# A change to a kernel

A Trainium2 kernel in raw Bass. Each change is traced through the code before it is run; then its result is given, and at the end why.

## The inputs

From the reference program:

~~~python
D_MODEL = 2048
BATCH = 1
SEQ = 512
DEPTH = 1
DEC_BATCH = 8
DEC_SEQ = 1
PAST_LEN = 256
PAGE_SIZE = 128
HEAD_DIM = 64
N_HEADS = 16
D_ATTN = N_HEADS * HEAD_DIM
D_CONV = D_MODEL - D_ATTN
CONV_W = 3
DIL_STEPS = 128
DILATIONS = (1, 4, 16)
WINDOWS = tuple(DIL_STEPS * d for d in DILATIONS)
W_MAX = max(WINDOWS)
N_BUCKETS = 32
MAX_EXACT = N_BUCKETS // 2
MAX_DIST = W_MAX
D_FF = ((8 * D_MODEL + 2) // 3 + 255) // 256 * 256
D_PLE = 256
EPS = 1e-6
SPLITS = [D_ATTN, 2 * D_ATTN, 3 * D_ATTN, 3 * D_ATTN + D_CONV, 3 * D_ATTN + 2 * D_CONV]
D_IN = 3 * D_ATTN + 3 * D_CONV
kernel_name = "hymba_dilated_swa_shortconv_step"
_drawn_inputs = setup_inputs
def setup_inputs(seed: int = 0) -> dict:
    key = jax.random.key(seed)
    ks = jax.random.split(key, 24)
    f32 = jnp.float32
    nrm = lambda k, shape, s=1.0: jax.random.normal(k, shape, f32) * s
    gain = lambda k, shape: 1.0 + 0.05 * jax.random.normal(k, shape, f32)
    L_buf = min(W_MAX, PAST_LEN)
    return {
        "x_prompt": nrm(ks[0], (BATCH, SEQ, D_MODEL)),
        "x_sample": nrm(ks[1], (DEC_BATCH, DEC_SEQ, D_MODEL)),
        "p_prompt": nrm(ks[2], (DEPTH, BATCH, SEQ, D_PLE)),
        "p_sample": nrm(ks[3], (DEPTH, DEC_BATCH, DEC_SEQ, D_PLE)),
        "cache_k": nrm(ks[4], (DEPTH, DEC_BATCH, L_buf, N_HEADS, HEAD_DIM)),
        "cache_v": nrm(ks[5], (DEPTH, DEC_BATCH, L_buf, N_HEADS, HEAD_DIM)),
        "state_conv": nrm(ks[6], (DEPTH, DEC_BATCH, CONV_W - 1, D_CONV)),
        "rel_bias": nrm(ks[7], (N_BUCKETS, N_HEADS), 0.5),
        "g_mix": gain(ks[8], (DEPTH, D_MODEL)),
        "w_in": nrm(ks[9], (DEPTH, D_MODEL, D_IN), D_MODEL ** -0.5),
        "q_norm": gain(ks[10], (DEPTH, HEAD_DIM)),
        "k_norm": gain(ks[11], (DEPTH, HEAD_DIM)),
        "conv_w": nrm(ks[12], (DEPTH, CONV_W, D_CONV), CONV_W ** -0.5),
        "g_attn_out": gain(ks[13], (DEPTH, D_ATTN)),
        "g_conv_out": gain(ks[14], (DEPTH, D_CONV)),
        "w_out": nrm(ks[15], (DEPTH, D_ATTN + D_CONV, D_MODEL), (D_ATTN + D_CONV) ** -0.5),
        "g_ffn": gain(ks[16], (DEPTH, D_MODEL)),
        "w_gate": nrm(ks[17], (DEPTH, D_MODEL, D_FF), D_MODEL ** -0.5),
        "w_up": nrm(ks[18], (DEPTH, D_MODEL, D_FF), D_MODEL ** -0.5),
        "w_down": nrm(ks[19], (DEPTH, D_FF, D_MODEL), D_FF ** -0.5),
        "g_ple": gain(ks[20], (DEPTH, D_MODEL)),
        "w_ple_gate": nrm(ks[21], (DEPTH, D_MODEL, D_MODEL), D_MODEL ** -0.5),
        "w_ple_proj": nrm(ks[22], (DEPTH, D_PLE, D_MODEL), D_PLE ** -0.5),
    }
def setup_inputs(seed=0):
    import zlib
    import numpy as np
    out = dict(_drawn_inputs(seed))
    spreads = {}
    factors = {'g_ple': 21.502}
    for name, (base, spread) in spreads.items():
        noise = np.random.default_rng([zlib.crc32(name.encode()), seed]).standard_normal(out[name].shape)
        drawn = base * np.exp(spread * noise) if base else spread * noise
        out[name] = __import__('jax').numpy.asarray(drawn.astype(out[name].dtype))
    for name, factor in factors.items():
        out[name] = (out[name] * factor).astype(out[name].dtype)
    return out
~~~

## The kernel

This version passes the check below. Parts that the changes do not touch are left out, as marked.

~~~python
from contextlib import ExitStack
import numpy as np
import concourse.bass as bass
from concourse import mybir
F32 = mybir.dt.float32
F32R = mybir.dt.float32r
ALU = mybir.AluOpType
ACT = mybir.ActivationFunctionType
X = mybir.AxisListType.X
P = 128
D_MODEL, SEQ, DEC, PAST = 2048, 512, 8, 256
HEADS, HD = 16, 64
# ... lines 13 to 19 left out
T = SEQ + DEC
HALF = T // 2
KT = D_MODEL // P
KA = D_ATTN // P
KC = D_CONV // P
QB = SEQ // P
# ... lines 26 to 28 left out
KP2 = KT // 2
EARLY = KP2 // 2
FT = D_FF // P
PAIRS = FT
TURN = 4
PASS = (4, 6, 6, 6)
PASSES = len(PASS)
PASS_K0 = [sum(PASS[:c]) for c in range(PASSES)]
GROUPS = KP2 * PASSES
DEEP = 5
WIDE = 6 * P
KCACHE = PAST // P
KP = D_PLE // P
BIAS_W = 640
# ... lines 43 to 48 left out
U_G = U_ATTN + KT
G_UNITS = 7 * PAIRS
U_D = U_G + G_UNITS
D_UNITS = 7 * GROUPS
U_PLE = U_D + D_UNITS
PT = 4
PLE_AHEAD = (D_UNITS - 3, D_UNITS - 2, D_UNITS - 1)
U_GATE = U_PLE + KT // PT
# ... lines 57 to 76 left out
KIND_AT = (0, 2, 1, 5, 3, 4, 6)
PART_OF = (0, 3, 1, 4, 5, 6, 2)
BEGINS = (0, 2, 5)
DOWN_UNITS = [(0, 0)] + [(g + (kind == 0), kind) for g in range(GROUPS) for kind in (1, 5, 2, 3, 0, 4, 6)
                         if g + (kind == 0) < GROUPS]
DOWN_AT = {unit: U_D + k for k, unit in enumerate(DOWN_UNITS)}
FIRST_AHEAD = {3: (0,), 4: (1, 2), 5: (3,), 6: (4,)}
SLOTS = (
    {kind: ((PART_OF[kind], 7, 4),) for kind in range(7)},
    {0: ((28, 1, 6),), 1: ((34, 1, 6),), 5: ((40, 1, 6),), 2: ((46, 1, 6),), 3: ((52, 1, 4), (56, 1, 2)),
     4: ((58, 1, 2), (0, 7, 4)), 6: ((3, 7, 4), (6, 7, 2))},
    {0: ((1, 7, 4), (20, 7, 2)), 1: ((4, 7, 4), (2, 7, 2)), 5: ((5, 7, 4), (16, 7, 2)), 2: ((28, 1, 6),),
     3: ((34, 1, 6),), 4: ((40, 1, 6),), 6: ((46, 1, 6),)},
    {0: ((52, 1, 4), (6, 7, 2)), 1: ((56, 1, 4), (0, 7, 2)), 5: ((3, 7, 4), (14, 7, 2)), 2: ((1, 7, 4), (20, 7, 2)),
# ... lines 91 to 102 stand in the diff
    large = MAX_EXACT + (np.log(n.astype(np.float32) / MAX_EXACT)
                         / np.float32(np.log(MAX_DIST / MAX_EXACT)) * (BUCKETS - MAX_EXACT)).astype(np.int32)
    bucket = np.where(dist < MAX_EXACT, dist, np.minimum(large, BUCKETS - 1))
    count = sum(((dist >= 0) & (dist % d == 0) & (dist <= d * DIL_STEPS)).astype(int) for d in DILATIONS)
    table = np.zeros((BUCKETS + 1, BIAS_W), np.float32)
    for x in range(BIAS_W):
# ... lines 109 to 114 left out
class Span:
    def __init__(self, first, per=0, turn=0):
        assert first % HILO == 0 and per % HILO == 0
        self.first, self.per, self.turn = first, per, turn
    def count(self, u):
        return self.turn * self.per + (self.first + u + 1)
    def landed(self, u):
        first = self.first - G_UNITS - D_UNITS if self.first >= U_D else self.first
        return self.turn * (16 * self.per // RAW) + 16 * ((first + u) // RAW + 1)
def build(nc, cache_k, cache_v, state_conv, rel_bias, w_in, w_out, w_ple_gate, w_gate, w_up, w_down,
          w_ple_proj, x_tiles, p_tiles, old_state, gains, table,
          y_tiles, k_tiles, v_tiles, u_tail, old_passed):
    bias_dram = nc.dram_tensor("bias_dram", (HEADS, BIAS_W), F32, kind="Internal").ap()
    skew_dram = nc.dram_tensor("skew_dram", (HEADS, P, SEQ), F32, kind="Internal").ap()
    row_dram = nc.dram_tensor("row_dram", (KA, DEC, 2, ROW_W), F32, kind="Internal").ap()
    h_dram = nc.dram_tensor("h_dram", (P, KT, T), F32, kind="Internal").ap()
    f_dram = nc.dram_tensor("f_dram", (P, 14, FT // 2, HALF), F32, kind="Internal").ap()
    ctx = ExitStack()
    def sem(name):
        return ctx.enter_context(nc.semaphore(name))
# ... lines 135 to 169 left out
    k_hi2 = sb("k_hi2", [P, 2, SEQ], F32R, mix)
    k_lo2 = sb("k_lo2", [P, 2, SEQ], F32R, mix)
    q_both1 = sb("q_both1", [P, SEQ], F32R, mix)
    v_both = sb("v_both", [P, QB, 2, P], F32R, mix)
    o_low = sb("o_low", [P, SEQ], scope=mix)
    u_t = sb("u_t", [P, 2 + T], scope=mix)
    skew = sb("skew", [P, 2, SEQ], scope=mix)
    prob = sb("prob", [P, 2, SEQ], scope=mix)
# ... lines 178 to 236 left out
    q_both = (sb("q_both0", [P, SEQ], F32R, early), q_both1)
# ... lines 238 to 255 left out
    down_11, down_21, down_12 = (flat[:, n * WIDE:(n + 1) * WIDE] for n in range(3))
# ... lines 257 to 259 left out
    def down_source(g, kind):
        return (down_11, down_b, down_12, down_a, down_22(g), down_a, down_b)[kind][:, 0:PASS[g // KP2] * P]
# ... lines 262 to 271 left out
    def slots(first, step, n):
        if step == 7:
            return tuple(half[:, first // 7:first // 7 + n, first % 7, :] for half in (xa_hi, xa_lo))
        if first >= 56:
            return tuple(slots_t[:, half, first - 56:first - 56 + n, :] for half in range(2))
        first -= 28
        low = (xb_lo_q if first < 12 else xb_lo_t).rearrange("p a b h -> p (a b) h")
        at = first if first < 12 else first - 12
        return (xb_hi.rearrange("p a b h -> p (a b) h")[:, first:first + n, :], low[:, at:at + n, :])
    def part_slots(c, kind):
        return [slots(first + i * step, step, 1) for first, step, n in SLOTS[c][kind] for i in range(n)]
# ... lines 283 to 289 left out
        return p_split[:, t, :, :]
    def part_hi(p, first, last):
        return (xa_hi if p < EARLY else xb_hi)[:, p % EARLY, first:last, :]
    def part_lo(p, first, last):
# ... lines 294 to 299 stand in the diff
    def bank(at):
        return acc[:, at[0], at[1], 0:HALF]
    def pair_of(tile):
        return tile.rearrange("p n (h t) -> p n h t", h=2)
    def first_ple(m):
        return (spare_low, acc_of(0), spare, acc_of(1))[m]
    def banks_of(parity, first=False):
# ... lines 307 to 320 left out
    s_wlo = sem("weights_split")
    s_unit = sem("unit_multiplied")
# ... lines 323 to 330 left out
    d_bias, d_skew, d_rows = sem("bias_stored"), sem("skew_stored"), sem("row_bias_stored")
# ... lines 332 to 345 left out
    l_kc, l_vc, l_row = sem("cached_k_landed"), sem("cached_v_landed"), sem("row_bias_landed")
    s_qb, s_mul, s_key, s_str, s_row, s_sexp, s_pc, s_spv, s_out = (
        sem("q_spread"), sem("keys_times_q"), sem("key_scores"), sem("samples_transposed"),
# ... lines 349 to 355 stand in the diff
    s_wv = sem("cached_values_times_prob")
    s_nsum, s_nroot, s_ninv = sem("norm_summed"), sem("norm_root"), sem("norm_rstd")
    l_res = [sem(f"residual_landed{i}") for i in range(2)]
# ... lines 359 to 362 left out
    d_h = [sem(f"h_stored{g}") for g in range(4)]
    d_fhi, d_flo = sem("hidden_hi_stored"), [sem(f"hidden_lo_stored{i}") for i in range(2)]
    l_part = [sem(f"hidden_part_landed{kind}") for kind in range(7)]
    d_acc = sem("residual_added")
    s_psq, s_pacc = sem("ple_pair_squared"), sem("ple_squares_added")
    l_11, l_21, l_12 = sem("block11_landed"), sem("block21_landed"), sem("block12_landed")
# ... lines 369 to 373 left out
    s_sum, s_sc = sem("blocks_added"), sem("pair_scaled")
# ... lines 375 to 388 left out
    def _(sp):
        def load(at, u, w, k0, nk, tile, width=P):
            if not (at.first + u < RAW):
                sp.wait_ge(s_wlo, at.count(u) - RAW)
                sp.sem_inc(s_freed, 1)
            sp.dma_start(wraw[:, u % RAW, 0:nk * width],
                         w[bass.ds(tile, 1), :, k0 * width:(k0 + nk) * width].squeeze(0)).then_inc(landed[u % RAW], 16)
        def load_x(g):
            sp.dma_start(hid[:, g * XP:(g + 1) * XP, :], x_tiles[:, g * XP:(g + 1) * XP, :]).then_inc(l_x[g], 16)
        def pair(at, j, first=False):
            for n, kind in enumerate(KINDS):
# ... lines 400 to 407 left out
        pair(FIRST, 0, first=True)
        with sp.Fori(0, KA - 1) as a:
            pair(Span(PAIR_UNITS, PAIR_UNITS, a), a + 1)
        for part, m0 in enumerate((KT // 2, 0)):
            with sp.Fori(0, 2) as i:
                at = Span(U_CONV + part * KT // 2, 4, i)
                for b in range(4):
                    load(at, b, w_out, KA, KC, i * 4 + (m0 + b))
        with sp.Fori(0, KT // 4) as i:
# ... lines 417 to 419 left out
        def block(to, w, row, parity, tile, landed_at):
            sp.dma_start(to, w[bass.ds(tile + row, 1), :, parity * UNIT:(parity + 1) * UNIT].squeeze(0)
                         ).then_inc(landed_at, 16)
        def block_pair(i, first=False, last=False):
            for e, w in enumerate((w_gate, w_up)):
                fresh = first and e == 0
                if not fresh:
                    sp.wait_ge(s_sum, i * 8 + (4 * e - 3))
                    sp.sem_inc(s_freed, 1)
                block(block_11, w, 0, 0, i * 2, l_11)
                if fresh:
                    block(block_21, w, 1, 0, i * 2, l_21)
                    block(block_22(0), w, 1, 1, i * 2, l_22[0])
                else:
                    sp.wait_ge(s_sum, i * 8 + (4 * e - 1))
                    sp.sem_inc(s_freed, 1)
                block(block_12, w, 0, 1, i * 2, l_12)
                if not fresh:
                    sp.wait_ge(s_sum, i * 8 + 4 * e)
                    sp.sem_inc(s_freed, 1)
                    block(block_21, w, 1, 0, i * 2, l_21)
                if last and e == 1:
                    continue
                if not fresh:
                    sp.wait_ge(s_wlo, i * 14 + (U_G + 7 * e - 1))
                    sp.sem_inc(s_freed, 1)
# ... lines 446 to 449 left out
        sp.wait_ge(s_o, 2 * KA)
        sp.wait_ge(s_out, 4 * KA)
        block_pair(0, first=True)
        with sp.Fori(1, PAIRS // 2 - 1) as i:
            block_pair(i)
        block_pair(PAIRS // 2 - 1, last=True)
        def down_block(g, to, row, parity, landed_at):
# ... lines 457 to 498 stand in the diff
            at = Span(U_GATE, 4, i)
            for b in range(2):
                load(at, 2 * b, w_ple_gate, 0, KU, i * 2 + b)
                load(at, 2 * b + 1, w_ple_gate, KU, KU, i * 2 + b)
        for h in range(2):
            sp.wait_ge(s_hy, h + 1)
            sp.dma_start(y_tiles[:, KT - 1, h * HALF:(h + 1) * HALF], hid2(KT - 1)[:, h * HALF:(h + 1) * HALF]
                         ).then_inc(d_last, 16)
    @block.tensor
    def _(pe):
        mm = nc.tensor.matmul
        def unit(at, u, operand, tiles, slot, first, last, ready=None, between=None, n0=0, signal=True, to=None):
            pe.wait_ge(s_wlo, at.count(u))
            to = acc_of(slot) if to is None else to
            for n, kt in enumerate(tiles):
# ... lines 514 to 520 left out
                begin, end = first and n == 0, last and n == len(tiles) - 1
# ... lines 522 to 527 left out
            if signal:
                done.then_inc(s_unit, 1)
# ... lines 530 to 533 left out
        def column_sums(tile):
            for b in range(QB):
                mm(aux[:, BANK_D, b:b + 1], tile[:, b * P:(b + 1) * P], ones[:, 0:1], start=True, stop=True)
            return mm(aux[0:DEC, BANK_D, QB:QB + 1], tile[:, SEQ:T], ones[:, 0:1], start=True, stop=True)
# ... lines 538 to 708 left out
        def first_products(at):
            to = banks_of(0, True)
            for u in range(4):
                pe.wait_ge(s_wlo, at.count(u))
# ... lines 713 to 724 left out
            done.then_inc(s_unit, 1)
# ... lines 726 to 728 left out
            for p in range(EARLY, KP2):
                pe.wait_ge(s_xp, p + 1)
                if p == KP2 - 1:
                    triple(to[1], 1, 1, p, True).then_inc(s_unit, 1)
                done = triple(to[2], 2, 2, p, True)
                if p == KP2 - 1:
                    done.then_inc(s_unit, 1)
                done = triple(to[3], 3, 3, p, True)
            done.then_inc(s_unit, 1)
        def gate_up(at, it, r, fresh=False):
# ... lines 739 to 743 left out
            for u in range(4 if first else 0, 7):
                w = 7 * r + u
                pe.wait_ge(s_wlo, at.count(w))
# ... lines 747 to 766 left out
                done.then_inc(s_unit, 1)
# ... lines 768 to 775 left out
        for g, kind in DOWN_UNITS:
            n, c, w = PAIRS + g, g // KP2, DOWN_AT[g, kind]
            pe.wait_ge(s_wlo, w + 1)
            if g % KP2 == 0:
                pe.wait_ge(l_part[kind], PARTS_LANDED[c][kind])
# ... lines 781 to 801 left out
            done.then_inc(s_unit, 1)
        at = Span(U_PLE)
        for i in range(KT // PT):
            pe.wait_ge(s_wlo, at.count(i))
            for n in range(PT):
# ... lines 807 to 809 left out
                if m == 1:
                    pe.wait_ge(s_0b, PAIRS + GROUPS - 1)
                    pe.wait_ge(s_1a, PAIRS + GROUPS - 1)
                if m == 2:
                    pe.wait_ge(s_0b, PAIRS + GROUPS)
                    pe.wait_ge(s_1a, PAIRS + GROUPS)
                    pe.wait_ge(s_11, PAIRS + GROUPS)
# ... lines 817 to 825 left out
                done.then_inc(s_unit if n == PT - 1 else s_pm, 1)
# ... lines 827 to 847 left out
        pe.wait_ge(s_wlo, at.count(3))
        for h in range(2):
            out, side = acc_of(1)[:, h, :], slice(h * HALF, (h + 1) * HALF)
            for part in range(2):
                for n in range(KU):
# ... lines 853 to 855 left out
                    done = products(out, w_h, w_l, x[:, 0, side], x[:, 1, side], part == 0 and n == 0,
                                    part == 1 and n == KU - 1)
            done.then_inc(s_half, 1)
    @block.scalar
    def _(act):
        on = nc.scalar.activation
        def split(at, u, width=UNIT):
            act.wait_ge(landed[u % RAW], at.landed(u))
            if not (at.first + u < HILO):
                act.wait_ge(s_unit, at.count(u) - HILO)
# ... lines 866 to 890 left out
        def q_hi(j):
            act.wait_ge(s_qk, 2 * j + 2)
            on(q_both[0][0:HD, :], q_t[0:HD, 0:SEQ], ACT.Copy)
            on(q_both[1][HD:P, :], q_t[HD:P, 0:SEQ], ACT.Copy).then_inc(s_qkhi, 1)
        def heads(j, a, g, last):
            if g == 7:
                if a is not None:
                    act.wait_ge(s_ssq, 2 * j)
                act.wait_ge(s_read, 6 * j + 3)
                if a is None:
                    act.wait_ge(s_vkq, 3)
                on(sq[:, :], k_t[:, :], ACT.Square).then_inc(s_sq, 1)
            if g == 8:
                act.wait_ge(s_ssq, 2 * j + 1)
                if a is not None:
# ... lines 906 to 910 left out
                if a is not None:
                    act.wait_ge(s_score, 8 * a + 8)
                for e in range(2):
                    rows = slice(e * HD, (e + 1) * HD)
                    done = on(k_hi2[rows, e, :], k_t[rows, 0:SEQ], ACT.Copy)
                done.then_inc(s_qkhi, 1)
                for e in range(2):
                    rows = slice((1 - e) * HD, (2 - e) * HD)
                    done = on(k_hi2[rows, e, :], k_t[e * HD:(e + 1) * HD, 0:SEQ], ACT.Copy)
# ... lines 920 to 923 left out
            if g == 10:
                act.wait_ge(s_nat, j + 1)
                if a is not None:
# ... lines 927 to 933 left out
                if not last:
                    q_hi(j)
        def pair(at, j, a, last=False):
            for g in range(PAIR_UNITS):
                split(at, g + HILO)
                if a is None and g < 4:
                    for t in X_SQUARES[g]:
                        square_x(t)
                if a is None and g == 5:
                    act.wait_ge(s_nsum, N_X)
# ... lines 944 to 949 stand in the diff
                if last and g == 10:
                    act.wait_ge(s_unit, U_CONV - 1)
                    for c in range(KC - 1):
# ... lines 953 to 972 left out
        on(bias_sb.rearrange("h (a w) -> h a w", a=2), aux[0:HEADS, BANK_S:BANK_D + 1, 0:BIAS_W // 2], ACT.Copy
# ... lines 974 to 979 left out
        with act.Fori(0, KA - 2) as a:
            pair(Span(PAIR_UNITS, PAIR_UNITS, a), a + 1, a)
        pair(Span((KA - 1) * PAIR_UNITS), KA - 1, KA - 2, last=True)
# ... lines 983 to 1005 left out
        def block_hi(at, it, r, v):
            w = 7 * r + v
            nn = it * 4 + r
            if v == 0:
                act.wait_ge(l_11, nn * 16 + 16)
                source = block_11
            elif v == 1:
                act.wait_ge(l_12, nn * 16 + 16)
# ... lines 1014 to 1017 left out
            else:
                act.wait_ge(s_sum, it * 16 + (4 * r + {2: 2, 3: 1, 4: 4, 6: 3}[v]))
                source = sum_2 if v in (2, 6) else sum_1
            act.wait_ge(s_unit, at.count(w) - HILO)
# ... lines 1022 to 1057 left out
        act.wait_ge(s_unit, U_G)
# ... lines 1059 to 1071 left out
        def gate_up(at, it, r, fresh=False, last=False):
# ... lines 1073 to 1078 left out
            for u in range(7):
                w = 7 * r + u
                if u in (0, 2, 3, 6) and not (first and u > 0):
                    act.wait_ge(s_unit, at.count(w))
# ... lines 1083 to 1109 left out
                if r % 2 == 1 and u == 2:
                    act.wait_ge(s_sc, n)
                    if fresh and r == 1:
                        act.wait_ge(d_h[3], 16)
# ... lines 1114 to 1121 left out
        def hidden_hi(i, source, first=False):
            act.wait_ge(s_f, i * 2 + 2)
            if not first:
                act.wait_ge(d_fhi, i * 16)
# ... lines 1126 to 1130 left out
        def down_hi_of(k):
            g, kind = DOWN_UNITS[k]
            n = PAIRS + g
            if kind == 0:
                act.wait_ge(l_11, 16 * (n + 1))
            elif kind == 2:
                act.wait_ge(l_12, 16 * (n + 1))
            elif kind == 4:
                act.wait_ge(l_22[n % 2], 16 * (n // 2 + 1))
            else:
                act.wait_ge(s_sum, 4 * n + {5: 1, 1: 2, 6: 3, 3: 4}[kind])
            act.wait_ge(s_unit, U_D + k - DEEP + 1 if k >= DEEP else U_D - 7 + (4, 5, 5, 6, 7)[k])
# ... lines 1143 to 1147 left out
        def ple_square(q):
# ... lines 1149 to 1151 left out
            if q == 1:
                act.wait_ge(s_unit, DOWN_AT[(PASSES - 1) * KP2 - 1, 6] + 1)
# ... lines 1154 to 1156 left out
        def split_ple(u):
            act.wait_ge(landed[u % RAW], Span(U_PLE).landed(u))
            act.wait_ge(s_unit, U_PLE + (-2, -1, 0, 0)[u])
# ... lines 1160 to 1165 left out
        it = PAIRS // TURN - 1
        for r in range(TURN):
            gate_up(Span(U_G + 7 * TURN * it), it, r, last=r == TURN - 1)
        for k, (g, kind) in enumerate(DOWN_UNITS):
            n, to = PAIRS + g, banks_of(g % 2)[KIND_AT.index(kind)]
            if g < KP2 and kind in (0, 1, 5, 6):
                act.wait_ge(s_unit, U_D + k + 1)
# ... lines 1173 to 1200 left out
        act.wait_ge(s_unit, U_PLE)
        for u in range(KT // PT):
            for n in range(PT):
                m = u * PT + n
                if n == 0 and u > 0:
                    act.wait_ge(s_read, T_PLE + u * PT)
                if n < PT - 1:
                    act.wait_ge(s_pm, u * (PT - 1) + n + 1)
# ... lines 1209 to 1234 left out
    def _(dve):
        V = nc.vector
        def split(at, u, width=UNIT):
            dve.wait_ge(s_whi, at.count(u))
            V.tensor_tensor(wlo[:, u % HILO, 0:width], wraw[:, u % RAW, 0:width],
                            whi[:, u % HILO, 0:width].bitcast(F32), ALU.subtract).then_inc(s_wlo, 1)
        def scaled(out, slot, by, source=None):
# ... lines 1242 to 1245 left out
        def attention(a, g, final=False):
# ... lines 1247 to 1252 left out
            if g == 5 or g == 9:
# ... lines 1254 to 1256 left out
                V.tensor_tensor(hid[rows, a, 0:SEQ], aux[rows, BANK_O, :], o_low[rows, :], ALU.add).then_inc(s_o, 1)
# ... lines 1258 to 1320 left out
            if g == 10:
# ... lines 1322 to 1328 left out
                for e in range(2):
                    V.tensor_copy(hid[e * HD:(e + 1) * HD, a, SEQ:T], out_s[e * HD:(e + 1) * HD, :, e]).then_inc(s_out, 1)
        def cached(t):
            return kv.rearrange("p (b t) (e d) -> p t b e d", t=KCACHE, e=2)[:, t, :, :, :]
        def keys_times_q(e):
            part = kv.rearrange("p (b t) f -> p b t f", t=KCACHE)[:, 4 * e:4 * e + 4, :, :]
            return V.tensor_tensor(part, part, aux[:, BANK_D, :].rearrange("p (b f) -> p b f", b=4)
                                   .unsqueeze(2).broadcast_to([P, 4, KCACHE, P]), ALU.mult)
        def norm_q(j, a):
            norm_head(q_t, ROWS["q"], 2 * j + 1)
            V.tensor_copy(qkv_s[:, 0, :], q_t[:, SEQ:T]).then_inc(s_cols, 1)
            if a is not None:
                dve.wait_ge(s_out, 4 * a + 1)
            V.tensor_copy(qkv_s[:, 2, :], v_t[:, SEQ:T]).then_inc(s_cols, 1)
# ... lines 1343 to 1357 left out
        def heads(j, a, g, last):
            if a is None and g == 5:
                dve.wait_ge(d_bias, 16)
                V.memset(u_t[:, 0:2], 0.0).then_inc(s_pad, 1)
            if g == 1:
                dve.wait_ge(s_unit, 12 * j + 2)
# ... lines 1364 to 1368 left out
            if g == 3:
                dve.wait_ge(s_unit, 12 * j + 4)
# ... lines 1371 to 1382 left out
            if g == 5:
                dve.wait_ge(s_unit, 12 * j + 6)
# ... lines 1385 to 1392 left out
            if a is None and g == 6:
                dve.wait_ge(s_xspread, 1)
                V.tensor_copy(rstd[:, 0:SEQ], aux[:, BANK_S, :])
                V.tensor_copy(rstd[:, SEQ:T], aux[:, BANK_D, 0:DEC]).then_inc(s_xwide, 1)
# ... lines 1397 to 1400 left out
            if g == 7:
                dve.wait_ge(s_unit, 12 * j + 8)
# ... lines 1403 to 1405 left out
            if g == 9:
                dve.wait_ge(s_unit, 12 * j + 10)
# ... lines 1408 to 1414 left out
            if g == 8:
                norm_head(k_t, ROWS["k"], 2 * j)
                V.tensor_copy(qkv_s[:, 1, :], k_t[:, SEQ:T]).then_inc(s_cols, 1)
# ... lines 1418 to 1428 left out
            if g == 11:
                dve.wait_ge(s_unit, 12 * j + 12)
# ... lines 1431 to 1458 left out
        def pair(at, j, a, last=False):
# ... lines 1460 to 1497 left out
        for i in range(KT):
            m = (KA + i) % KT
            if i == 0:
# ... lines 1501 to 1505 left out
                V.tensor_copy(rstd[:, SEQ:T], aux[:, BANK_D, 0:DEC]).then_inc(s_wide, 1)
# ... lines 1507 to 1509 left out
            dve.wait_ge(s_unit, U_CONV + i + 1)
# ... lines 1511 to 1533 left out
        def block_sum(at, it, r, n):
            nn = it * 4 + r
            if n == 1:
                dve.wait_ge(l_11, nn * 16 + 16)
                dve.wait_ge(l_21, nn * 16 + 16)
                dve.wait_ge(s_wlo, at.count(7 * r - 1))
                out, a, b = sum_1, block_11, block_21
            if n == 2:
                dve.wait_ge(l_22[r % 2], it * 32 + (r // 2 * 16 + 16))
                dve.wait_ge(s_sum, it * 16 + (4 * r + 1))
                out, a, b = sum_2, sum_1, block_22(r)
            if n == 3:
                dve.wait_ge(l_12, nn * 16 + 16)
                dve.wait_ge(s_wlo, at.count(7 * r + 2))
                dve.wait_ge(s_sum, it * 16 + (4 * r + 2))
                out, a, b = sum_2, sum_2, block_12
            if n == 4:
                dve.wait_ge(s_wlo, at.count(7 * r + 3))
                out, a, b = sum_1, block_21, block_22(r)
            V.tensor_tensor(out, a, b, ALU.add).then_inc(s_sum, 1)
        def block_lo(at, r, v):
# ... lines 1555 to 1557 left out
            V.tensor_tensor(wlo[:, w % HILO, :], source, whi[:, w % HILO, :].bitcast(F32), ALU.subtract
                            ).then_inc(s_wlo, 1)
# ... lines 1560 to 1567 left out
        def parts_added(p):
# ... lines 1569 to 1574 left out
            to, half, g1_minus = sums_of(p), b12[:, p % 2, :], odd_minus[:, p:p + 1]
# ... lines 1576 to 1607 left out
        for m in range(KT):
            dve.wait_ge(s_unit, m + (U_ATTN + 1))
# ... lines 1610 to 1627 left out
        dve.wait_ge(d_h[0], 16)
# ... lines 1629 to 1635 left out
        dve.wait_ge(d_h[1], 16)
# ... lines 1637 to 1639 left out
        dve.wait_ge(d_h[2], 16)
# ... lines 1641 to 1676 left out
        def gate_up(at, it, r, fresh=False, last=False):
# ... lines 1678 to 1684 left out
            for u in range(7):
                w = 7 * r + u
                if u in (1, 4, 5) or first and u == 6:
                    dve.wait_ge(s_unit, at.count(w))
# ... lines 1689 to 1692 left out
                if u == 1:
                    dve.wait_ge(s_q0, n + 1)
                    if r % 2 == 0 and not fresh:
                        dve.wait_ge(d_flo[r // 2], it * 48)
                    if r % 2 == 1:
                        if fresh and r == 1:
                            dve.wait_ge(d_h[3], 16)
# ... lines 1700 to 1706 left out
                if first and u == 1:
                    dve.wait_ge(s_unit, at.count(2))
                    V.tensor_tensor(v2_t, to[2], q0_t, ALU.add).then_inc(s_v2c, 1)
                    dve.wait_ge(s_unit, at.count(3))
# ... lines 1711 to 1745 left out
        def down_sum(g, kind):
            n, width = PAIRS + g, PASS[g // KP2] * P
            a, b = down_a[:, 0:width], down_b[:, 0:width]
            if kind == 1:
                dve.wait_ge(l_11, 16 * (n + 1))
                dve.wait_ge(l_21, 16 * (n + 1))
                dve.wait_ge(l_22[n % 2], 16 * (n // 2 + 1))
                dve.wait_ge(s_wlo, U_D if g == 0 else DOWN_AT[g - 1, 3] + 1)
                V.tensor_tensor(a, down_11[:, 0:width], down_21[:, 0:width], ALU.add).then_inc(s_sum, 1)
                dve.wait_ge(s_sum, 4 * n + 1)
                if g > 0:
                    dve.wait_ge(s_wlo, DOWN_AT[g - 1, 6] + 1)
                V.tensor_tensor(b, a, down_22(g)[:, 0:width], ALU.add).then_inc(s_sum, 1)
            if kind == 2:
                dve.wait_ge(l_12, 16 * (n + 1))
                dve.wait_ge(s_wlo, DOWN_AT[g, 1] + 1)
                V.tensor_tensor(b, b, down_12[:, 0:width], ALU.add).then_inc(s_sum, 1)
            if kind == 3:
                dve.wait_ge(s_wlo, DOWN_AT[g, 5] + 1)
                V.tensor_tensor(a, down_21[:, 0:width], down_22(g)[:, 0:width], ALU.add).then_inc(s_sum, 1)
        def down_ahead(k):
# ... lines 1767 to 1769 left out
            dve.wait_ge(s_whi, U_D + k + 1)
            V.tensor_tensor(deep(wlo, k)[:, 0:width], down_source(g, kind), deep(whi, k)[:, 0:width].bitcast(F32),
                            ALU.subtract).then_inc(s_wlo, 1)
        def ple_lo(m):
            dve.wait_ge(s_xhi, m + (2 * KT + 1))
            V.scalar_tensor_tensor(ple_slot(m)[:, 1, :], hid2(m), cols[:, ROWS["ple"] + m:ROWS["ple"] + m + 1],
                                   ple_slot(m)[:, 0, :].bitcast(F32), ALU.mult, ALU.subtract).then_inc(s_x, 1)
# ... lines 1777 to 1781 left out
        for r in range(TURN):
            gate_up(Span(U_G), 0, r, fresh=True)
        with dve.Fori(1, PAIRS // TURN - 1) as it:
            for r in range(TURN):
                gate_up(Span(U_G, 7 * TURN, it), it, r)
        it = PAIRS // TURN - 1
        for r in range(TURN):
            gate_up(Span(U_G + 7 * TURN * it), it, r, last=r == TURN - 1)
        for k, (g, kind) in enumerate(DOWN_UNITS):
            n, to = PAIRS + g, banks_of(g % 2)[KIND_AT.index(kind)]
            c = g // KP2
            if kind in (2, 3, 4) or c > 0:
                dve.wait_ge(s_unit, U_D + k + 1)
            if c > 0 and kind == 0:
                if c == 1:
                    dve.wait_ge(d_acc, 16 * (g - KP2 + 1))
# ... lines 1798 to 1806 left out
            if kind == 2:
                dve.wait_ge(s_q0, n + 1)
                if g == 2:
                    dve.wait_ge(d_fhi, 16 * (PAIRS // 2))
                    for half in range(2):
                        dve.wait_ge(d_flo[half], 48 * (PAIRS // 4))
# ... lines 1813 to 1825 left out
            if k == 0:
                pair_scaled(PAIRS - 1, up_t[:, :, :])
            if k == 1:
                hidden_last(PAIRS // 2 - 1, tmp[:, 2:4, :])
            if k == 2:
                hidden_sums(PAIRS // 2 - 1, tmp[:, 2:4, :], (d_flo[0], 48 * (PAIRS // 4)))
            if k == 3:
                hidden_lo(PAIRS // 2 - 1, tmp[:, 2:4, :])
            if k == 4:
                hidden_sums_lo(PAIRS // 2 - 1)
# ... lines 1836 to 1838 left out
                for t in range(KP):
                    V.tensor_tensor(p_slot(t)[:, 1, :], p_t[:, t, :], p_slot(t)[:, 0, :].bitcast(F32), ALU.subtract
                                    ).then_inc(s_p2, 1)
            if q >= 2 and kind == 6:
# ... lines 1843 to 1855 stand in the diff
        dve.wait_ge(s_ninv, N_PLE)
        dve.wait_ge(s_0b, PAIRS + GROUPS)
        def gate(i, first_turn=False, last_turn=False):
            at = Span(U_GATE + 4 * i)
            for b in range(2):
# ... lines 1861 to 1874 left out
                dve.wait_ge(s_unit, at.count(2 * b + 1))
                scaled(res[:, 0, :], b, rstd).then_inc(s_read, 1)
                dve.wait_ge(s_sig, m + (PAIRS // 2 + 1))
# ... lines 1878 to 1889 left out
    def _(pool):
# ... lines 1891 to 1898 left out
        def load_keys(a):
            pool.dma_start(kv[:, :, :], cache_k[0].rearrange("b (t p) h d -> p (b t) (h d)", p=P)[
                :, :, bass.ts(a, P)]).then_inc(l_kc, 16)
        def load_bias(a):
            pool.dma_start(row_bias[:, :], row_dram[a].rearrange("b e i -> (b e) i")).then_inc(l_row, 16)
        def load_skew(a):
            pool.dma_start(skew[:, :, :], skew_dram[bass.ds(a * 2, 2)].rearrange("e p y -> p e y")).then_inc(l_skew, 16)
        def load_values(a):
            pool.wait_ge(s_key, 4 * a + 2)
            apart()
            pool.dma_start(kv[:, :, :], cache_v[0].rearrange("b (t p) h d -> p (b t) (h d)", p=P)[
# ... lines 1910 to 1932 stand in the diff
            add_squares(acc_attn, hid[:, a, :], 4 * a + (SQ_X + 2))
        def store_rows(j):
            pool.wait_ge(s_read, 6 * j + 1)
            apart()
            pool.dma_start(v_tiles[:, bass.ds(j, 1), :].squeeze(1), v_t[:, :]).then_inc(d_v, 16)
            pool.wait_ge(s_qk, 2 * j + 1)
            apart()
            pool.dma_start(k_tiles[:, bass.ds(j, 1), :].squeeze(1), k_t[:, :]).then_inc(d_k, 16)
            pool.wait_ge(s_u, j + 1)
            apart()
            pool.dma_start(u_tail[:, bass.ds(j, 1), :].squeeze(1), u_t[:, SEQ:T + 2]).then_inc(d_u, 16)
# ... lines 1944 to 1946 left out
                        pattern=[[-1, P]], channel_multiplier=1).then_inc(s_const, 1)
        pool.dma_start(rel[0:BUCKETS, :], rel_bias).then_inc(l_table, 16)
        pool.dma_start(table_sb[:, :], table).then_inc(l_table, 16)
# ... lines 1950 to 1974 stand in the diff
        pool.wait_ge(s_conv, 1)
        add_squares(acc_conv, hid[:, KA, :], SQ_X)
        def pair(a, fresh=False):
            attention(a, fresh)
# ... lines 1979 to 1981 left out
        pair(0, fresh=True)
        pool.wait_ge(d_skew2, 64)
        with pool.Fori(1, KA - 1) as a:
# ... lines 1985 to 2000 left out
        for m in range(KT):
            pool.wait_ge(s_h, m + (KT + 1))
            if m % 4 == 3:
                pool.dma_start(h_dram[:, m - 3:m + 1, :], hid[:, m - 3:m + 1, :]).then_inc(d_h[m // 4], 16)
        def store_hidden(i, s):
            source = tmp[:, 2 * s:2 * s + 2, :]
            pool.wait_ge(s_fhi, i * 2 + 2)
            apart()
            pool.dma_start(f_dram[:, 0:7, bass.ds(i, 1), :].squeeze(2), f_hi[:, :, :].bitcast(F32)).then_inc(d_fhi, 16)
            pool.wait_ge(s_flo, i * 3 + 3)
            apart()
# ... lines 2012 to 2028 stand in the diff
            pool.wait_ge(s_y, m * 2 + 2)
            pool.dma_start(y_tiles[:, m, :], hid2(m)).then_inc(d_y, 16)
        pool.wait_ge(d_y, 16 * (KT - 1))
        pool.wait_ge(d_last, 32)
        pool.wait_ge(d_state, 16)
    ctx.close()
def laid_out(inputs):
# ... lines 2036 to 2051 left out
    weights["in_w_ple_proj"] = columns("w_ple_proj", PT * P)
    return {**weights, "in_x_tiles": tiles(x), "in_p_tiles": tiles(p), "in_old_state": tiles(old),
            "in_gains": np.ascontiguousarray(np.concatenate(rows).T)}
def kernel(**inputs):
# ... lines 2056 to 2074 left out
    return (y[None, :SEQ], y[SEQ:, None], k[:SEQ].reshape(1, 1, SEQ, HEADS, HD), v[:SEQ].reshape(1, 1, SEQ, HEADS, HD),
            u[None, None, :2], k[SEQ:].reshape(1, DEC, 1, HEADS, HD), v[SEQ:].reshape(1, DEC, 1, HEADS, HD),
            conv_sample[None])
~~~

## The check

Each version is built for the chip and then run in the instruction-level simulator with its race detector on. The run must end, and the outputs must be finite and agree with the reference within bounds. A version can fail by a data race, a semaphore race, a deadlock, NaN or inf, wrong values, a read of memory that it has not written, or a refusal by the build. The simulator fills memory that was never written with NaN and refuses most reads of bytes that still belong to an earlier tile.

## Change 1, to the kernel above

~~~diff
--- before.py
+++ after.py
@@ -91,12 +91,6 @@
      3: ((4, 7, 4), (2, 7, 2)), 4: ((5, 7, 4), (16, 7, 2)), 6: ((28, 1, 6),)},
 )
 PARTS_LANDED = [{kind: 32 * sum(len(SLOTS[b][kind]) for b in range(c + 1)) for kind in range(7)} for c in range(PASSES)]
-PART_LOADS = {1: ((1, 0, None),), 2: ((1, 1, None),), 3: ((1, 5, None),), 4: ((1, 2, None),), 5: ((1, 3, None),),
-              7: ((1, 4, (7, 0)),), 8: ((1, 6, (7, 5)),),
-              10: ((2, 0, (7, 6)),), 11: ((2, 1, None),), 12: ((2, 5, None),), 15: ((2, 2, (15, 0)),),
-              16: ((2, 3, (15, 1)), (2, 4, (15, 5)), (2, 6, (15, 2))),
-              18: ((3, 0, (15, 6)),), 19: ((3, 1, None),), 20: ((3, 5, None),), 23: ((3, 2, (23, 0)),),
-              24: ((3, 3, (23, 1)), (3, 4, (23, 5)), (3, 6, (23, 2)))}
 def bucket_table():
     dist = SEQ - 1 - np.arange(BIAS_W)
     n = np.maximum(dist, 1)
@@ -294,6 +288,9 @@
         if p < EARLY:
             return xa_lo[:, p, first:last, :]
         return xb_lo_q[:, p - EARLY, first:last, :] if first < 3 else xb_lo_t[:, p - EARLY, first - 3:last - 3, :]
+    def skewed(first, last):
+        shifted = bias_dram[first:last, P - 1:P - 1 + SEQ]
+        return bass.AP(tensor=shifted.tensor, offset=shifted.offset, ap=[[BIAS_W, last - first], [-1, P], [1, SEQ]])
     acc = ctx.enter_context(nc.psum_tensor("acc", [P, 2, 2, 512], F32))
     aux = ctx.enter_context(nc.psum_tensor("aux", [P, 4, 512], F32))
     BANK_S, BANK_D, BANK_T, BANK_O = range(4)
@@ -349,7 +346,7 @@
         sem("row_step"), sem("row_exponentials"), sem("prob_columns"), sem("cached_values_weighted"),
         sem("sample_step"))
     s_wide = sem("conv_rstd_spread")
-    d_skew2 = sem("late_skew_stored")
+    d_skew0, d_skew2 = sem("first_skew_stored"), sem("late_skew_stored")
     s_xspread = sem("first_rstd_transposed")
     s_xwide = sem("first_rstd_spread")
     s_olow = sem("low_values_weighted_moved")
@@ -457,42 +454,26 @@
             c, pair = g // KP2, g % KP2
             at = parity * (FT // 2) * P + PASS_K0[c] * P
             sp.dma_start(to[:, 0:PASS[c] * P], w_down[2 * pair + row, :, at:at + PASS[c] * P]).then_inc(landed_at, 16)
-        def down_part(c, kind):
-            k0, part = PASS_K0[c], PART_OF[kind]
-            for first, step, n in SLOTS[c][kind]:
-                for half, to in enumerate(slots(first, step, n)):
-                    sp.dma_start(to.bitcast(F32), f_dram[:, 7 * half + part, k0:k0 + n, :]).then_inc(l_part[kind], 16)
-                k0 += n
+        def next_11(g):
+            sp.wait_ge(s_sum, 4 * (PAIRS + g - 1) + 1)
+            down_block(g, down_11, 0, 0, l_11)
+        def next_12_21(g):
+            sp.wait_ge(s_wlo, DOWN_AT[g - 1, 2] + 1)
+            down_block(g, down_12, 0, 1, l_12)
+            sp.wait_ge(s_sum, 4 * (PAIRS + g - 1) + 4)
+            down_block(g, down_21, 1, 0, l_21)
         sp.wait_ge(s_sum, 4 * PAIRS)
         down_block(0, down_11, 0, 0, l_11)
         down_block(0, down_21, 1, 0, l_21)
         down_block(0, down_22(0), 1, 1, l_22[0])
         down_block(0, down_12, 0, 1, l_12)
         down_block(1, down_22(1), 1, 1, l_22[1])
-        for u, kind in enumerate(KIND_AT):
-            sp.wait_ge(s_unit, U_D - 7 + u + 1)
-            down_part(0, kind)
         for g in range(1, GROUPS):
-            n = PAIRS + g
-            sp.wait_ge(s_sum, 4 * (n - 1) + 1)
-            down_block(g, down_11, 0, 0, l_11)
-            sp.wait_ge(s_wlo, DOWN_AT[g - 1, 2] + 1)
-            down_block(g, down_12, 0, 1, l_12)
-            sp.wait_ge(s_sum, 4 * (n - 1) + 4)
-            down_block(g, down_21, 1, 0, l_21)
+            next_11(g)
+            next_12_21(g)
             if g + 1 < GROUPS:
                 sp.wait_ge(s_wlo, DOWN_AT[g - 1, 4] + 1)
                 down_block(g + 1, down_22(g + 1), 1, 1, l_22[(g + 1) % 2])
-            if g == 1:
-                sp.wait_ge(s_unit, U_D)
-            if g == 5:
-                for half in range(2):
-                    sp.wait_ge(d_flo[half], 48 * (PAIRS // 4))
-                sp.wait_ge(d_fhi, 16 * (PAIRS // 2))
-            for c, kind, freed in PART_LOADS.get(g, ()):
-                if freed:
-                    sp.wait_ge(s_unit, DOWN_AT[freed] + 1)
-                down_part(c, kind)
         for i in range(KT // PT):
             load(Span(U_PLE), i, w_ple_proj, 0, KP, i, PT * P)
         with sp.Fori(0, KT // 2) as i:
@@ -944,6 +925,12 @@
                     on(gsq[:, 0:QB], aux[:, BANK_D, 0:QB], ACT.Sqrt, bias=EPS, scale=1.0 / D_MODEL)
                     on(gsq[0:DEC, QB:QB + 1], aux[0:DEC, BANK_D, QB:QB + 1], ACT.Sqrt, bias=EPS, scale=1.0 / D_MODEL
                        ).then_inc(s_nroot, 1)
+                if a is None and 4 <= g <= 10:
+                    if g == 4:
+                        act.wait_ge(d_bias, 16)
+                    first = 2 * (g - 3)
+                    act.dma_start(skew_dram[first:first + 2], skewed(first, first + 2)
+                                  ).then_inc(d_skew if first < KA else d_skew2, 16)
                 if a is not None:
                     attention(a, g)
                 heads(j, a, g, last)
@@ -1843,13 +1830,15 @@
                 ple_added(q - 1)
         split(Span(U_PLE), 3)
         for u in range(KT // PT):
-            for m in range(u * PT, (u + 1) * PT):
-                ple_lo(m)
-            if u == 1:
+            ple_lo(u * PT)
+            ple_lo(u * PT + 1)
+            if u == 2:
                 ple_added(KP2 - 1)
             dve.wait_ge(s_unit, U_PLE + u + 1)
             dve.wait_ge(s_read, T_PLE + u * PT + PT - 1)
             V.tensor_copy(halves(proj(u * PT + PT - 1)), first_ple(PT - 1)).then_inc(s_read, 1)
+            ple_lo(u * PT + 2)
+            ple_lo(u * PT + 3)
             split(Span(U_PLE), u + HILO)
         dve.wait_ge(s_nroot, N_PLE)
         V.reciprocal(rstd[:, :], rstd[:, :]).then_inc(s_ninv, 1)
@@ -1910,23 +1899,16 @@
                 :, :, bass.ts(a, P)]).then_inc(l_vc, 16)
         def attention(a, fresh=False):
             load_values(a)
-            if fresh:
-                store_skew(8, 10)
-                store_skew(10, 12)
             pool.wait_ge(s_row, 5 * a + 1)
             apart()
             load_bias(a + 1)
-            if fresh:
-                store_skew(12, 14)
             pool.wait_ge(s_spv, a + 1)
             apart()
             load_keys(a + 1)
-            if fresh:
-                store_skew(14, 16)
             pool.wait_ge(s_biased, 8 * a + 8)
             apart()
             if fresh:
-                pool.wait_ge(d_skew, 16 * 4)
+                pool.wait_ge(d_skew, 16 * 3)
             load_skew(a + 1)
             pool.wait_ge(s_o, 2 * a + 2)
             pool.wait_ge(s_out, 4 * a + 4)
@@ -1950,25 +1932,17 @@
         pool.wait_ge(s_bias, 1)
         pool.dma_start(bias_dram, bias_sb[:, :]).then_inc(d_bias, 16)
         pool.wait_ge(d_bias, 16)
-        def store_skew(first, last):
-            shifted = bias_dram[first:last, P - 1:P - 1 + SEQ]
-            shifted = bass.AP(tensor=shifted.tensor, offset=shifted.offset,
-                              ap=[[BIAS_W, last - first], [-1, P], [1, SEQ]])
-            pool.dma_start(skew_dram[first:last], shifted).then_inc(d_skew if first < KA else d_skew2, 16)
-        store_skew(0, 2)
+        pool.dma_start(skew_dram[0:2], skewed(0, 2)).then_inc(d_skew0, 16)
         for e in range(2):
             rows = bias_dram[e:HEADS:2, PAST - 1:PAST - 1 + ROW_W]
             pool.dma_start(row_dram[:, :, e, :], rows.unsqueeze(1).broadcast_to([KA, DEC, ROW_W])).then_inc(d_rows, 16)
         load_keys(0)
         pool.wait_ge(d_rows, 32)
         load_bias(0)
-        pool.wait_ge(d_skew, 16)
+        pool.wait_ge(d_skew0, 16)
         load_skew(0)
         pool.wait_ge(s_const, CONSTANTS)
         pool.wait_ge(s_xspread, 1)
-        for n in range(1, 4):
-            pool.wait_ge(s_unit, 4 + n)
-            store_skew(2 * n, 2 * n + 2)
         pool.dma_start(old_passed, state_conv[0, :, 1, :]).then_inc(d_state, 16)
         pool.wait_ge(s_vkq, 3)
         store_rows(0)
@@ -2012,17 +1986,54 @@
             pool.dma_start(f_dram[:, 7, bass.ds(i, 1), :].squeeze(1), source[:, 0, 0:HALF]).then_inc(d_flo[s], 16)
             pool.dma_start(f_dram[:, 8:10, bass.ds(i, 1), :].squeeze(2), halves(source[:, 1, :])).then_inc(d_flo[s], 16)
             pool.dma_start(f_dram[:, 10:14, bass.ds(i, 1), :].squeeze(2), f_sums).then_inc(d_flo[s], 16)
-        with pool.Fori(0, PAIRS // TURN) as it:
-            for half in range(2):
-                store_hidden(it * 2 + half, half)
-        for g in range(4):
-            pool.wait_ge(d_h[g], 16)
-        for q in range(KP2):
+        def down_part(c, kind):
+            k0, part = PASS_K0[c], PART_OF[kind]
+            for first, step, n in SLOTS[c][kind]:
+                for half, to in enumerate(slots(first, step, n)):
+                    pool.dma_start(to.bitcast(F32), f_dram[:, 7 * half + part, k0:k0 + n, :]
+                                   ).then_inc(l_part[kind], 16)
+                k0 += n
+        def down_part_after(c, kind, freed):
+            pool.wait_ge(s_unit, DOWN_AT[freed] + 1)
+            down_part(c, kind)
+        def add_residual(q):
             n = PAIRS + q + 1
             for out in (s_11, s_1b, s_1a, s_0b):
                 pool.wait_ge(out, n)
+            if q > 0:
+                pool.wait_ge(d_acc, 16 * q)
             pool.dma_start(hid2_pair(q), h_dram[:, 2 * q:2 * q + 2, :], accum_op=ALU.add).then_inc(d_acc, 16)
-            pool.wait_ge(d_acc, 16 * (q + 1))
+        with pool.Fori(0, PAIRS // TURN - 1) as it:
+            for half in range(2):
+                store_hidden(it * 2 + half, half)
+        store_hidden(PAIRS // 2 - 2, 0)
+        for g in range(4):
+            pool.wait_ge(d_h[g], 16)
+        for u, kind in enumerate(KIND_AT):
+            pool.wait_ge(s_unit, U_D - 7 + u + 1)
+            down_part(0, kind)
+        store_hidden(PAIRS // 2 - 1, 1)
+        for g in range(GROUPS):
+            c, q = divmod(g, KP2)
+            if c == 0 and q in (2, 3, 4, 5, 6):
+                if q == 6:
+                    pool.wait_ge(d_fhi, 16 * (PAIRS // 2))
+                    for half in range(2):
+                        pool.wait_ge(d_flo[half], 48 * (PAIRS // 4))
+                down_part_after(1, (0, 1, 5, 2, 3)[q - 2], (g - 1, 1))
+            if c in (1, 2) and q in (2, 3, 4):
+                down_part_after(c + 1, (0, 1, 5)[q - 2], (g - 1, 1))
+            if 5 <= g < 5 + KP2:
+                pool.wait_ge(s_unit, DOWN_AT[g, 1] + 1)
+                add_residual(g - 5)
+            if c == 0 and q == KP2 - 1:
+                down_part_after(1, 4, (g, 0))
+                down_part_after(1, 6, (g, 5))
+            if c in (1, 2) and q == KP2 - 1:
+                down_part_after(c + 1, 2, (g, 0))
+                down_part_after(c + 1, 3, (g, 1))
+                down_part_after(c + 1, 4, (g, 5))
+                down_part_after(c + 1, 6, (g, 2))
         pool.wait_ge(s_unit, DOWN_AT[(PASSES - 1) * KP2 - 1, 6] + 1)
         pool.dma_start(p_t[:, :, :], p_tiles).then_inc(l_p, 16)
         for m in range(KT - 1):
~~~

### Trace

1. Hunks in diff order.
- `PART_LOADS` is removed; `SLOTS` and `PARTS_LANDED` stay.
- `skewed(first, last)` becomes a shared helper over `bias_dram`, with steps `[BIAS_W],[-1],[1]`.
- `d_skew0` is a new semaphore.
- sp loses `down_part`, its `s_unit`, `d_flo` and `d_fhi` waits and all part loads; `next_11` and `next_12_21` wrap the old block loads.
- act issues seven skew stores at g=4..10 of the first pair.
- DVE reorders `ple_lo`, and `ple_added(KP2 - 1)` moves from u==1 to u==2.
- pool loses `store_skew`, and its skew waits become `d_skew0` 16 and `d_skew` 48.
- pool takes over part loads and interleaves them with `store_hidden` and `add_residual`.

2. Constants: KA=8, KP2=8, GROUPS=32, D_FF=5632, FT=PAIRS=44, TURN=4 and PASS=(4,6,6,6), which sums to 22=FT/2. There are 22 hidden stores, i=0..21.

3. Skew counts. `first = 2 * (g - 3)` gives 2,4,6,8,10,12,14. Three are below 8, so `d_skew` reaches 48; four go to `d_skew2`, reaching 64. Pool waits `16 * 3` before `load_skew(1)`, which reads heads 2..3, and `d_skew2` 64 before the loop. Three DMAs share `d_skew`, and the Trainium skill on DMA says intermediate counts prove nothing, but both thresholds are full totals. Heads 0..1 have `d_skew0`, so no wait mixes the two issuers.

4. Could act read `bias_dram` early, or block? At g==4 it does `act.wait_ge(d_bias, 16)`. Pool stores `bias_dram` after `s_bias`, which the unchanged act copy of `bias_sb` precedes. Pool then needs neither skew count until attention(0), and act issues at g=4..6 without waiting for attention(0). The operand is DRAM to DRAM, float32 both sides, no cast and no accumulate, so an ACT-queue DMA is legal. Its inner run is 512 floats, and the descriptors are far below 65,535 per engine.

5. Removed pool waits `s_unit, 4 + n` only spaced the stores. Nothing they read beyond `bias_dram` is involved, and `bias_dram` has one writer.

6. sp block loads. Do the removed `s_unit` waits protect `down_11` of g=1? `next_11(1)` waits `s_sum >= 4*PAIRS+1`, as before. The removed wait reached U_D, which counts no down unit. The guard is the `s_sum` increment in DVE order. The exact placement of that sum in the last gate turn is in left-out lines, and unchanged. `down_12`, `down_21` and `down_22` keep their `s_wlo` and `s_sum` waits.

7. Hidden stores. `Fori(0, 10)` covers i=0..19; then `store_hidden(20, 0)` and later `store_hidden(21, 1)`. Parity and the `tmp[:, 2:4]` source for 21 match `hidden_last(PAIRS // 2 - 1, tmp[:, 2:4, :])`. Totals are 22×16 on `d_fhi` and 11×48 on each `d_flo`, matching the waits.

8. Does delaying store 21 behind the pass-0 loads deadlock? Pool waits `s_unit` up to U_D. Those are gate units, which precede hidden 21; its steps run at k=0..4 of the down loop. `hidden_sums` at k==2 waits `d_flo[0]` 528, satisfied by store 20, already issued. Act's `hidden_hi(21)` waits `d_fhi` 336, stores 0..20. DVE at g==2 waits for store 21, which pool issues before waiting for any down unit. No cycle appears.

9. Are pass-0 reads of `f_dram` rows 0..3 ordered after their writes, given that one queue does not order a read after a write? Pool passed `s_fhi >= 42` and `s_flo >= 63` for i=20; act's `hidden_hi(20)` required `d_fhi >= 320`, and DVE waited `d_flo[r // 2], it * 48`, which at it=10 means ten stores per parity. Rows 0..19 have therefore landed. The same chain covers pass 1's rows 4..9. Rows 20 and 21 may be in flight but are not read.

10. Slots in pass 1. Kinds 0,1,5,2 at g=2..5 go to 28..51, after (1,1)..(4,1), past U_D. Kind 3 at g=6 uses 52..57, after the full `d_fhi` and `d_flo` waits, as the old g==5 did. Kind 4 writes part 0 (pass-0 kind 0) after (7,0). Kind 6 writes part 3 (kind 1) and part 6 rows 0..1 (kind 5) after (7,5); unit order puts (7,1) before it.

11. Pass 2. Kinds 0,1,5 at g=10,11,12 overwrite pass-0 parts 1,6,4,2,5 after (9,1) and later, past (7,6). Kinds 2,3,4,6 overwrite 28,34,40,46, freed by pass-1 kinds 0,1,5,2; waits at g=15 are (15,0),(15,1),(15,5),(15,2). (15,0) lies among g=14's units, earlier than the rest.
Pass 3: kinds 0,1,5 at g=18..20 reuse pass-1 kinds 3,4,6 after (17,1). Kinds 2,3,4,6 reuse pass-2 kinds 0,1,5,2 after (23,0),(23,1),(23,5),(23,2). All the old guards are present.

12. Counts on `l_part[kind]`: two DMAs of 16 per slot run equal 32 per run, matching `PARTS_LANDED`. A next pass loads only after PE has met the previous pass's full count, so the increments cannot mix.

13. Residuals. Could moving them later starve DVE? Pool issues `add_residual(g - 5)` for g=5..12; DVE at g=8..15 kind 0 needs `16 * (g - KP2 + 1)`. Residual 0 is issued after (5,1) and needed at (8,0). Residual 7 is issued after (12,1) and needed at (15,0). Each after the first waits `d_acc, 16 * q` first, so one accumulate is in flight. The four evacuation waits on pair q remain, and the last is awaited by DVE at g=15.

14. Pool progress at g=7: `add_residual(2)` needs `d_acc` 32, then (7,0) and (7,5). PE needs pass-1 kinds 4 and 6 only at (8,4) and (8,6). At g=15 the last load waits (15,2), needed at (16,6). Pool's later waits follow in PE order. Many short DMAs now share the Pool ring; the Trainium skill warns of carveout overflow, but no printed line gives a refusal or stall here.

15. DVE PLE order. Each trip does two `ple_lo`, the wait, the `s_read` copy, two more `ple_lo` and the split. `s_x` still counts in m order 0..15. The copy now needs fewer `s_xhi` increments than before. `ple_added(7)` precedes the final `s_nroot` wait and the u==2 unit wait. Whether Act or PE depends on it inside the loop is in left-out lines; the visible waits show no cycle.

16. Forecast: the riskiest new access is pool's overwrite of live hidden slots, closed by `down_part_after`'s `pool.wait_ge(s_unit, DOWN_AT[freed] + 1)`. The residual delay is closed by a lead of three groups. Nothing printed breaks, so a pass is expected; the residual risk is a deadlock through left-out PLE lines.

Verdict before the run: it passes the check (chance of passing: 77 in 100).

### Result

The version passed the check. It also gave the right result on a Trainium2 chip.

## Why change 1 passed

A near version failed with a semaphore race:

~~~text
SemaphoreRace: Activation (I-10141) increments semaphore 126:skew_stored from 16 to 32 and is not ordered after Pool (I-16134)'s wait for it >= 16, which can be met by Pool (I-16131) (incremented it to 16) and also by this update: on hardware the wait may pass after either.
~~~

From that version to this one:

~~~diff
--- before.py
+++ after.py
@@ -347,5 +347,5 @@
         sem("sample_step"))
     s_wide = sem("conv_rstd_spread")
-    d_skew2 = sem("late_skew_stored")
+    d_skew0, d_skew2 = sem("first_skew_stored"), sem("late_skew_stored")
     s_xspread = sem("first_rstd_transposed")
     s_xwide = sem("first_rstd_spread")
@@ -1909,5 +1909,5 @@
             apart()
             if fresh:
-                pool.wait_ge(d_skew, 16 * 4)
+                pool.wait_ge(d_skew, 16 * 3)
             load_skew(a + 1)
             pool.wait_ge(s_o, 2 * a + 2)
@@ -1933,5 +1933,5 @@
         pool.dma_start(bias_dram, bias_sb[:, :]).then_inc(d_bias, 16)
         pool.wait_ge(d_bias, 16)
-        pool.dma_start(skew_dram[0:2], skewed(0, 2)).then_inc(d_skew, 16)
+        pool.dma_start(skew_dram[0:2], skewed(0, 2)).then_inc(d_skew0, 16)
         for e in range(2):
             rows = bias_dram[e:HEADS:2, PAST - 1:PAST - 1 + ROW_W]
@@ -1940,5 +1940,5 @@
         pool.wait_ge(d_rows, 32)
         load_bias(0)
-        pool.wait_ge(d_skew, 16)
+        pool.wait_ge(d_skew0, 16)
         load_skew(0)
         pool.wait_ge(s_const, CONSTANTS)
~~~

The easiest place to break is Pool's wait for the store of heads 0 and 1, because the skew stores now come from two issuers. Pool stores heads 0 and 1; Activation stores heads 2 to 15 from g == 4, gated by `d_bias` and not by Pool's wait. The line that keeps it right is `pool.dma_start(skew_dram[0:2], skewed(0, 2)).then_inc(d_skew0, 16)`, paired with `pool.wait_ge(d_skew0, 16)`: one DMA alone can meet that wait.

The near version put Pool's store on `d_skew` too and waited for 16. The message says that Pool (I-16131) can meet I-16134's wait, and so can Activation's update I-10141, which nothing orders after the wait or after the increment that the wait counts. The later `16 * 4` was the full total of four stores. It becomes `16 * 3` because one store left the semaphore.

In the kernel before the change, Pool itself waited for `d_skew` 16 before issuing any further skew store, which protected the same threshold.

The deciding rule is in the message, and the Trainium skill's DMA page agrees: with two DMAs in flight on one semaphore, a partial count does not show which data landed.

The trace in hindsight. The forecast was right. Step 3 decided it: three Activation stores bring `d_skew` to 48, four bring `d_skew2` to 64, and `d_skew0` keeps heads 0 and 1 apart, so every threshold is a full total. The near version's message confirms that separation. The 22 hidden stores, `d_flo` 528, `d_fhi` 336, the slot reuse of passes 1 to 3 and the residual lead all recount. Step 16 names slot overwrites as the riskiest access; they hold by `down_part_after`, but the run of the near version points to step 3. Step 15 rested on left-out lines for `ple_added(KP2 - 1)`, and step 6 on the unseen placement of a sum. The pass settles the doubted deadlock; it also settles step 14's carveout doubt for these shapes, since the chip run was right.

To carry over. When DMAs that share a semaphore are split between two issuing engines, check that each wait needs the full total of every increment that can be in flight, or that each increment it leaves out is ordered after the wait or after the increments it counts, or that the partial wait has a semaphore of its own.
